# A change to a kernel

A Trainium2 kernel in raw Bass for eight cores. Each change is traced through the code before it is run; then its result is given, and at the end why.

## The inputs

From the reference program:

~~~python
D_MODEL = 1024
BATCH = 1
SEQ = 512
DEPTH = 1
MEM_LEN = 256
MLA_HEADS = 8
MLA_Q_RANK = 256
MLA_KV_RANK = 128
MLA_NOPE = 64
MLA_ROPE = 32
MLA_V = 64
ROPE_THETA = 10000.0
SB_HEADS = 8
SB_HEAD_DIM = 64
X_HEADS = 4
X_HEAD_DIM = 128
D_FF = -(-8 * D_MODEL // (3 * 256)) * 256
Q_BLOCK = 128
EPS = 1e-6
SB_WIDTH = SB_HEADS * SB_HEAD_DIM
IN_SPLITS = (MLA_Q_RANK, MLA_KV_RANK, MLA_ROPE, SB_WIDTH, SB_WIDTH, SB_WIDTH, D_MODEL, D_MODEL)
D_IN = MLA_Q_RANK + MLA_KV_RANK + MLA_ROPE + 3 * SB_WIDTH + 2 * D_MODEL
kernel_name = "hybrid_mla_stickbreaking_gated_block"
_drawn_inputs = setup_inputs
def setup_inputs(seed: int = 0) -> dict:
    key = jax.random.key(seed)
    ks = jax.random.split(key, 24)
    def w(k, shape, fan_in):
        return jax.random.normal(k, shape, jnp.float32) * (fan_in ** -0.5)
    def gain(k, shape):
        return 1.0 + 0.01 * jax.random.normal(k, shape, jnp.float32)
    L = DEPTH
    return {
        "x": jax.random.normal(ks[0], (BATCH, SEQ, D_MODEL), jnp.float32),
        "mem": jax.random.normal(ks[1], (BATCH, MEM_LEN, D_MODEL), jnp.float32),
        "positions": jnp.broadcast_to(jnp.arange(SEQ, dtype=jnp.int32)[None, :], (BATCH, SEQ)),
        "g_mix": gain(ks[2], (L, D_MODEL)),
        "w_in": w(ks[3], (L, D_MODEL, D_IN), D_MODEL),
        "b_gate": 0.01 * jax.random.normal(ks[4], (L, 2, D_MODEL), jnp.float32),
        "g_q_lat": gain(ks[5], (L, MLA_Q_RANK)),
        "w_uq": w(ks[6], (L, MLA_Q_RANK, MLA_HEADS * (MLA_NOPE + MLA_ROPE)), MLA_Q_RANK),
        "g_kv_lat": gain(ks[7], (L, MLA_KV_RANK)),
        "w_ukv": w(ks[8], (L, MLA_KV_RANK, MLA_HEADS * (MLA_NOPE + MLA_V)), MLA_KV_RANK),
        "w_a_proj": w(ks[9], (L, MLA_HEADS * MLA_V, D_MODEL), MLA_HEADS * MLA_V),
        "w_b_proj": w(ks[10], (L, SB_WIDTH, D_MODEL), SB_WIDTH),
        "w_o": w(ks[11], (L, D_MODEL, D_MODEL), D_MODEL),
        "g_x": gain(ks[12], (L, D_MODEL)),
        "g_mem": gain(ks[13], (L, D_MODEL)),
        "w_xq": w(ks[14], (L, D_MODEL, X_HEADS * X_HEAD_DIM), D_MODEL),
        "w_xkv": w(ks[15], (L, D_MODEL, 2 * X_HEADS * X_HEAD_DIM), D_MODEL),
        "w_xo": w(ks[16], (L, X_HEADS * X_HEAD_DIM, D_MODEL), X_HEADS * X_HEAD_DIM),
        "g_ffn": gain(ks[17], (L, D_MODEL)),
        "w_gate": w(ks[18], (L, D_MODEL, D_FF), D_MODEL),
        "w_up": w(ks[19], (L, D_MODEL, D_FF), D_MODEL),
        "w_down": w(ks[20], (L, D_FF, D_MODEL), D_FF),
        "g_final": gain(ks[21], (D_MODEL,)),
    }
def setup_inputs(seed=0):
    import zlib
    import numpy as np
    out = dict(_drawn_inputs(seed))
    spreads = {}
    factors = {'g_mix': 8.0,
     'b_gate': 8.0,
     'g_q_lat': 8.0,
     'g_kv_lat': 8.0,
     'g_x': 8.0,
     'g_mem': 8.0,
     'g_ffn': 8.0,
     'g_final': 5.482}
    for name, (base, spread) in spreads.items():
        noise = np.random.default_rng([zlib.crc32(name.encode()), seed]).standard_normal(out[name].shape)
        drawn = base * np.exp(spread * noise) if base else spread * noise
        out[name] = __import__('jax').numpy.asarray(drawn.astype(out[name].dtype))
    for name, factor in factors.items():
        out[name] = (out[name] * factor).astype(out[name].dtype)
    return out
~~~

## The kernel

This version passes the check below. Parts that the changes do not touch are left out, as marked.

~~~python
from contextlib import ExitStack
import concourse.bass as bass
import numpy as np
from concourse import mybir
from concourse.alu_op_type import AluOpType as ALU
F32 = mybir.dt.float32
F32R = mybir.dt.float32r
I32 = mybir.dt.int32
ACT = mybir.ActivationFunctionType
AX_X = mybir.AxisListType.X
CORES = 8
P = 128
S = 512
OWN = S // CORES
D = 1024
KD = D // P
NT = S // P
MEM = 256
NH, NOPE, ROPE, DV = 8, 64, 32, 64
QK = NOPE + ROPE
QR, KVR = 256, 128
SBD = 64
PAIRS = NH // 2
XH, XD = 4, 128
# ... lines 25 to 30 left out
SB_SCALE = SBD ** -0.5
# ... lines 32 to 34 left out
KB = 1024
C_CQ, C_CKV, C_SBQ = 0, QR, QR + KVR + ROPE
C_SBK, C_SBV = C_SBQ + 512, C_SBQ + 1024
C_G = C_SBV + 512
VC = (KVR + ROPE + 512) // 2
# ... lines 40 to 62 stand in the diff
SLOT += [CYCLE[n % len(CYCLE)] for n in range(U_END - len(SLOT))]
TURN = [SLOT[:u + 1].count(SLOT[u]) for u in range(U_END)]
def build(nc, x, xo, mem, small, ukv, stream, out):
    with ExitStack() as ctx:
# ... lines 67 to 85 left out
        ident, ones = sb("ident", [P, P]), sb("ones", [P, P])
# ... lines 87 to 90 left out
        rs_own, rs_q, rs_x, rs_xs, rs_f = (sb(n, [P, 1]) for n in ("rs_own", "rs_q", "rs_x", "rs_xs", "rs_f"))
        rs_tok, rs_z, ss_c, rs_c = (sb(n, [P, NT]) for n in ("rs_tok", "rs_z", "ss_c", "rs_c"))
# ... lines 93 to 104 left out
        h_own = sb("h_own", [P, KD, OWN])
        cq_sum, cq_t, sq_q = (sb(n, [P, 2, OWN]) for n in ("cq_sum", "cq_t", "sq_q"))
        oa_t, ob_t = sb("oa_t", [P, PAIRS, OWN]), sb("ob_t", [P, PAIRS, OWN])
        xp = sb_at("xp", [P, 2, MEM], F32, at[0])
        sig = sb("sig", [P, 16, OWN])
# ... lines 110 to 112 left out
        act_row = [sb("act_row0", [P, S])]
        spare_rows = [slot_m, slot_m + 2 * KB] + [at[0] + 2 * KB * n for n in range(4)]
        act_row.append(sb("act_row1", [P, S]))
        dve_row = [sb(f"dve_row{n}", [P, S]) for n in range(3)]
# ... lines 117 to 121 left out
        c_raw = sb("c_raw", [P, NT, KVR + ROPE])
        kr_tmp, kr_one, kr = sb("kr_tmp", [P, NT, ROPE]), sb("kr_one", [P, NT, ROPE]), sb("kr", [P, NT, PAIRS, ROPE])
        cn_t, kr_t, q_abs = (sb(n, [P, S]) for n in ("cn_t", "kr_t", "q_abs"))
# ... lines 125 to 128 left out
        cn = sb("cn", [P, NT, KVR])
        sbq_diag = sb("sbq_diag", [P, PAIRS, P])
        w_kv = sb("w_kv", [P, 1024])
        c1 = at[0]
        a0 = region(32 * KB)
        x_t, h_lo = sb_at("x_t", [P, KD, S], F32, a0), sb_at("h_lo", [P, KD, S], F32R, a0)
        h_hi = sb_at("h_hi", [P, KD, S], F32R, a0 + 16 * KB)
        probs, p_t, stick, sp = (sb_at(n, [P, NT, S], F32, a0 + 8 * KB * i) for i, n in enumerate(("probs", "p_t", "stick", "sp")))
# ... lines 137 to 139 left out
        o_lat = sb_at("o_lat", [P, S], F32, a0 + 12 * KB)
        xk, xv = sb_at("xk", [P, XH, MEM], F32, a0), sb_at("xv", [P, 2, S], F32, a0 + 4 * KB)
        b0 = region(16 * KB)
        x_sq = sb_at("x_sq", [P, KD, S], F32, b0)
        sbk, sbv = sb_at("sbk", [P, PAIRS, S], F32, b0), sb_at("sbv", [P, NT, S], F32, b0 + 8 * KB)
        h0 = region(16 * KB)
        w_hi = [sb_at(f"w_hi{s}", [P, 2048], F32R, h0 + 8 * KB * s) for s in range(2)]
        mem_hi = sb_at("mem_hi", [P, KD, MEM], F32R, h0 + 8 * KB)
        f_t = sb_at("f_t", [P, FF // P, OWN], F32, h0 + 8 * KB)
        f_s = [sb_at(f"f_s{n}", [P, 4, OWN], F32, h0 + 14 * KB + KB * n) for n in range(2)]
        mem_t, mem_lo = sb_at("mem_t", [P, KD, MEM], F32, at[0]), sb("mem_lo", [P, KD, MEM], F32R)
# ... lines 151 to 154 left out
        mem_sum = sb("mem_sum", [P, MEM])
        w_raw, w_lo = [], []
# ... lines 157 to 165 left out
        ps = [ctx.enter_context(nc.psum_tensor(f"ps{b}", [P, S], F32)) for b in range(8)]
# ... lines 167 to 170 left out
        small_in, rows_in, xo_in, ukv_in, mem_in, y_out = map(sem, ("small_in", "rows_in", "xo_in", "ukv_in", "mem_in", "y_out"))
        pool_const, masks_ok, zero_ok, memsq_ok, pool_step = map(sem, ("pool_const", "masks_ok", "zero_ok", "memsq_ok", "pool_step"))
        dve_step, act_step = sem("dve_step"), sem("act_step")
        unit_done, stat_mm, rs_ok = sem("unit_done"), sem("stat_mm"), sem("rs_ok")
        hi_ok, lo_ok, sq_sum_ok = sem("hi_ok"), sem("lo_ok"), sem("sq_sum_ok")
        trig_arg, trig_ok = sem("trig_arg"), sem("trig_ok")
        h_own_ok, sq_own_ok, x_sum_ok, x_sq_ok, h_hi_ok, h_ok = map(sem, ("h_own_ok", "sq_own_ok", "x_sum_ok", "x_sq_ok", "h_hi_ok", "h_ok"))
        c_raw_ok, sbv_a_ok, sbv_b_ok, cn_ok, kr_ok, rs_z_ok = map(sem, ("c_raw_ok", "sbv_a_ok", "sbv_b_ok", "cn_ok", "kr_ok", "rs_z_ok"))
        cq_row_ok, cq_mm, cq_sum_ok, cq_t_ok, sq_q_ok = map(sem, ("cq_row_ok", "cq_mm", "cq_sum_ok", "cq_t_ok", "sq_q_ok"))
        qn_row_ok, rope_row_ok, nope_mm, rope_mm, q_diag_ok, q_rope_ok = map(
            sem, ("qn_row_ok", "rope_row_ok", "nope_mm", "rope_mm", "q_diag_ok", "q_rope_ok"))
        kt_mm, cn_t_ok, kr_t_ok, sbk_mm, sbk_ok, q_abs_mm, q_abs_ok = map(
            sem, ("kt_mm", "cn_t_ok", "kr_t_ok", "sbk_mm", "sbk_ok", "q_abs_mm", "q_abs_ok"))
        sbq_row_ok, sbq_mm, sbq_ok = map(sem, ("sbq_row_ok", "sbq_mm", "sbq_ok"))
        s_mm, s_min_ok, e_ok, p_ok, p_t_mm, pt_act_ok, pt_dve_ok = map(
            sem, ("s_mm", "s_min_ok", "e_ok", "p_ok", "p_t_mm", "pt_act_ok", "pt_dve_ok"))
        o_lat_mm, o_lat_ok, uv_mm, oa_ok = map(sem, ("o_lat_mm", "o_lat_ok", "uv_mm", "oa_ok"))
        g_row_ok, g_mm, g_bias_ok, g_exp_ok, sig_ok = map(sem, ("g_row_ok", "g_mm", "g_bias_ok", "g_exp_ok", "sig_ok"))
        z_mm, z_ok, l_ok, sp_ok, sums_ok, w_mm, a_ok, pvb_mm, ob_ok = map(
            sem, ("z_mm", "z_ok", "l_ok", "sp_ok", "sums_ok", "w_mm", "a_ok", "pvb_mm", "ob_ok"))
        mem_stat, mn_ok, mem_hi_ok, mem_lo_ok, xv_ok, xk_ok = map(sem, ("mem_stat", "mn_ok", "mem_hi_ok", "mem_lo_ok", "xv_ok", "xk_ok"))
# ... lines 192 to 200 left out
        def fl(ap):
            return ap.bitcast(F32)
# ... lines 203 to 212 left out
        def tok(t):
            return slice(t * P, (t + 1) * P)
        class Steps:
            def __init__(self, eng, s):
                self.eng, self.sem, self.n = eng, s, 0
            def link(self, ins):
                ins.then_inc(self.sem, 1)
                self.n += 1
                self.eng.wait_ge(self.sem, self.n)
# ... lines 222 to 228 stand in the diff
            def unit(u):
                if SLOT[u] in SLOT[:u]:
                    sp_q.wait_ge(unit_done, max(v for v in range(u) if SLOT[v] == SLOT[u]) + 1)
                elif SLOT[u] >= S_MORE:
                    sp_q.wait_ge(pvb_mm, 2)
                elif SLOT[u] >= S_EARLY:
                    sp_q.wait_ge(uv_mm, 1)
                    sp_q.wait_ge(z_ok, NT)
# ... lines 237 to 243 stand in the diff
                        part = stream[OFFS[u] + i * P * c // 2:OFFS[u] + (i + 1) * P * c // 2]
                        sp_q.dma_start(w_raw[SLOT[u]][:, i * c // 2:(i + 1) * c // 2], part.rearrange("(p c) -> p c", p=P)).then_inc(done, 16)
                    return
                sp_q.dma_start(w_raw[SLOT[u]][:, 0:c], stream[OFFS[u]:OFFS[u + 1]].rearrange("(p c) -> p c", p=P)).then_inc(raw_in[SLOT[u]], 16)
# ... lines 248 to 257 left out
                va_piece(0, k)
            for n in range(2):
# ... lines 260 to 268 stand in the diff
                    sp_q.dma_start(mem_t[:, :, :], mem).then_inc(mem_in, 16)
            for i in range(2):
                f = slice(4 * i, 4 * i + 4)
                sp_q.wait_ge(y_ok, i + 1)
# ... lines 273 to 275 left out
        def _(pe):
            def three(acc, l_hi, l_lo, r_hi, r_lo, start, stop):
                pe.matmul(acc, l_hi, r_hi, start=start, stop=False)
                pe.matmul(acc, l_hi, r_lo, start=False, stop=False)
                return pe.matmul(acc, l_lo, r_hi, start=False, stop=stop)
            def by_depth(u, acts, bank, n, k_first=0, kts=4, start=True, stop=True):
                arrived(pe, u)
                w = w_raw[SLOT[u]]
                for kk in range(kts):
                    half = slice(kk % 2 * OWN, (kk % 2 + 1) * OWN)
                    last = pe.matmul(ps[bank][half, 0:n], acts[:, k_first + kk, :], w[:, kk * n:(kk + 1) * n],
                                     start=start and kk < 2, stop=stop and kk >= kts - 2)
                last.then_inc(unit_done, 1)
# ... lines 289 to 291 left out
            def by_columns(u, acts, bank, k_first, start, stop, n=S):
                arrived(pe, u)
                w = w_raw[SLOT[u]]
                kts = 2048 // (2 * n)
                for kk in range(kts):
                    for i in range(2):
                        c = (2 * kk + i) * n
                        last = pe.matmul(ps[bank][i * OWN:(i + 1) * OWN, 0:n], acts[:, k_first + kk, :], w[:, c:c + n],
                                         start=start and kk == 0, stop=stop and kk == kts - 1)
                last.then_inc(unit_done, 1)
# ... lines 302 to 318 left out
            def row_sums(bank, n):
                pe.wait_ge(sq_sum_ok, n)
                for half in range(2):
                    last = pe.matmul(ps[bank][half * OWN:(half + 1) * OWN, 0:1], sq_sum[:, :], ones[:, 0:1], start=True, stop=True)
                last.then_inc(stat_mm, 1)
# ... lines 324 to 329 left out
            def flip(bank, row, n):
                for k in range(n):
                    last = pe.transpose(ps[bank][:, tok(k)], row[:, tok(k)], ident[:, :])
                return last
            def values(s, first):
# ... lines 335 to 341 stand in the diff
                        if not first and k == 0:
                            pe.wait_ge(c_raw_ok, t + 1)
                            pe.wait_ge(sbv_a_ok, t + 1)
                        last = three(ps[t][:, 0:VC], h_hi[:, k, tok(t)], h_lo[:, k, tok(t)],
                                     w_hi[HI_SLOT[s]][:, c], w_lo[SLOT[u]][:, c], k == 0, k == KD - 1)
                last.then_inc(unit_done, 1)
# ... lines 348 to 354 left out
            pe.wait_ge(pool_const, 1)
            pe.wait_ge(x_sum_ok, 1)
# ... lines 357 to 379 stand in the diff
                pe.wait_ge(lo_ok, split_count(s))
                for n in range(first, first + steps):
                    h, k = n // KD, n % KD
                    c = slice((h * KD + k) * P, (h * KD + k + 1) * P)
                    last = three(ps[bank][:, h * MEM:(h + 1) * MEM], w_hi[HI_SLOT[s]][:, c], w_lo[SLOT[u]][:, c],
                                 mem_hi[:, k, :], mem_lo[:, k, :], k == 0, k == KD - 1)
                if first + steps == 2 * KD:
# ... lines 387 to 395 stand in the diff
                if first + steps == 2 * KD:
# ... lines 397 to 402 stand in the diff
                c = k * NH * QK
                w = w_raw[SLOT[U_UQ]]
# ... lines 405 to 411 left out
            last.then_inc(kt_mm, 1)
            pe.wait_ge(kr_ok, 2)
            pe.wait_ge(sbv_b_ok, 2)
# ... lines 415 to 476 stand in the diff
                    last = pe.matmul(ps[t][:, tok(i)], sbk[:, i, tok(t)], sbq_diag[:, i, :], start=i == 0, stop=True, skip_group_check=True)
# ... lines 478 to 484 stand in the diff
            pe.wait_ge(oa_ok, 2)
            by_columns(U_A, oa_t, 4, 0, True, False)
# ... lines 487 to 507 left out
            def values_product(n, t, pairs):
                for i in pairs:
                    bank = 6 if i < 2 else 3
# ... lines 511 to 615 left out
        def _(act):
            steps = Steps(act, act_step)
            def inv_rms(dst, src, size):
                steps.link(act.activation(dst, src, ACT.Ln, scale=1.0 / size, bias=eps_c[0:dst.shape[0], :]))
                act.activation(dst, dst, ACT.Exp, scale=-0.5).then_inc(rs_ok, 1)
# ... lines 621 to 627 stand in the diff
                else:
# ... lines 629 to 635 stand in the diff
            act.preload_act_table_set("natural_log_exp_and_others")
            act.wait_ge(pool_const, 1)
            act.activation(tri_r[:, :], neg_tri[:, :], ACT.Copy).then_inc(tri_ok, 1)
            act.activation(ones_r[:, :], neg_ones[:, :], ACT.Copy).then_inc(tri_ok, 1)
            act.wait_ge(small_in, 16)
            for k in range(KD):
                act.wait_ge(x_in[X_CHUNK[k]], 16)
# ... lines 643 to 667 stand in the diff
            act.preload_act_table_set("natural_log_exp_and_others")
            act.wait_ge(cq_sum_ok, 1)
            act.activation(sq_q[:, :, :], cq_sum[:, :, :], ACT.Square).then_inc(sq_q_ok, 1)
            act.wait_ge(stat_mm, 3)
# ... lines 672 to 722 stand in the diff
            def sums_hi(n):
                act.wait_ge(sums_ok, n + 1)
                act.activation(after_hi[n][:, :], sp_after[n][:, :], ACT.Copy).then_inc(after_hi_ok, 1)
# ... lines 726 to 742 left out
            for n, t in enumerate((3, 2, 1, 0)):
                act.wait_ge(w_mm, n + 1)
                act.activation(stick[:, t, :], ps[t][:, :], ACT.Exp).then_inc(a_ok, 1)
                if n == 1:
                    act.wait_ge(unit_done, U_A + 2)
                    for i in range(2):
# ... lines 749 to 754 stand in the diff
            def squares(src, ready, done):
# ... lines 756 to 796 left out
        def _(pool):
# ... lines 798 to 805 left out
            steps.link(pool.memset(neg_tri[:, :], -1.0))
            pool.affine_select(out=neg_tri[:, :], in_=neg_tri[:, :], compare_op=ALU.is_ge, fill=0.0, base=0,
# ... lines 808 to 814 stand in the diff
            for t in range(NT):
                pool.tensor_scalar(mask_sb[:, t, :], par[:, R_QROW:R_QROW + OWN], par[:, R_KI + t:R_KI + t + 1], NEG, ALU.is_le, ALU.mult).then_inc(masks_ok, 1)
            pool.wait_ge(mem_in, 16)
            steps.link(pool.tensor_tensor(mem_sum[:, :], mem_t[:, 0, :], mem_t[:, 0, :], ALU.mult))
            for k in range(1, KD):
                steps.link(pool.tensor_tensor(mem_sq[:, :], mem_t[:, k, :], mem_t[:, k, :], ALU.mult))
                last = pool.tensor_tensor(mem_sum[:, :], mem_sum[:, :], mem_sq[:, :], ALU.add)
                if k < KD - 1:
                    steps.link(last)
            last.then_inc(memsq_ok, 1)
# ... lines 825 to 833 stand in the diff
            dve.memset(ones[:, :], 1.0).then_inc(warm_ok, 1)
# ... lines 835 to 839 left out
            for k in range(KD):
                dve.wait_ge(h_hi_ok, k + 1)
                if k:
# ... lines 843 to 863 stand in the diff
            a, tn = ang[:, :, :], turns[:, :, :]
            steps.link(dve.tensor_copy(pos_f[:, :], par[:, R_POS:R_POS + NT + 1].bitcast(I32)))
            steps.link(dve.tensor_tensor(a, par[:, R_FREQ:R_FREQ + ROPE].unsqueeze(1).to_broadcast([P, NT + 1, ROPE]),
                                         pos_f[:, :].unsqueeze(2).to_broadcast([P, NT + 1, ROPE]), ALU.mult))
            for unit in (4096.0, 1.0):
                steps.link(dve.tensor_scalar(tn, a, 1.0 / (2 * np.pi * unit), magic, ALU.mult, ALU.add))
                steps.link(dve.tensor_scalar(tn, tn, magic, unit, ALU.subtract, ALU.mult))
                for c in (c1, c2, c3):
                    steps.link(dve.scalar_tensor_tensor(out=a, in0=tn, scalar=-c, in1=a, op0=ALU.mult, op1=ALU.add))
            pi32 = 3.1415925
# ... lines 874 to 890 stand in the diff
                dve.tensor_tensor(tmp(h, ROPE), src(0, h), trig(sin_t, h, ROPE), ALU.mult)
# ... lines 892 to 894 left out
            dve.wait_ge(c_raw_ok, NT)
            rope(kr_one[:, :, :], lambda i, j: kr_tmp[:, :, i:j], lambda i, j: c_raw[:, :, KVR + i:KVR + j],
                 lambda tr, i, j: tr[:, 0:NT, i:j]).then_inc(kr_ok, 1)
# ... lines 898 to 927 stand in the diff
            diagonal(sbq_diag, 7, sbq_ok)
            dve.wait_ge(rs_ok, 5)
            for k in range(KD):
# ... lines 931 to 939 stand in the diff
                dve.tensor_tensor_reduce(out=probs[:, i, :], in0=ps[i][:, :], in1=mask_mla[:, :], scale=-MLA_SCALE, scalar=3.0e38,
                                         op0=ALU.add, op1=ALU.min, accum_out=stat[:, i:i + 1]).then_inc(s_min_ok, 1)
            dve.wait_ge(e_ok, PAIRS)
# ... lines 943 to 959 stand in the diff
                                         in1=mask_sb[:, t:t + 1, :].to_broadcast([P, NH, OWN]), op0=ALU.mult, op1=ALU.add).then_inc(z_ok, 1)
# ... lines 961 to 977 left out
            def sums_lo(n):
                dve.wait_ge(after_hi_ok, n + 1)
                dve.wait_ge(sums_ok, 2)
                dve.tensor_tensor(after_lo[n][:, :], sp_after[n][:, :], fl(after_hi[n][:, :]), ALU.subtract).then_inc(after_lo_ok, 1)
            softplus(0)
# ... lines 983 to 989 stand in the diff
            soft_lo(1)
# ... lines 991 to 1003 left out
            for g, bank in enumerate((6, 3)):
                dve.wait_ge(pvb_mm, g + 1)
                for half in range(2):
                    r = slice(half * OWN, (half + 1) * OWN)
# ... lines 1008 to 1013 stand in the diff
                dve.tensor_tensor(m_t[:, f, :], m_t[:, f, :], m_a[:, f, :], ALU.add).then_inc(m_ok, 1)
            split_lo(9)
            def residual(n, new, old, banks, added, h, row, done=None):
                for i, f in halves(n):
                    dve.tensor_tensor(new[:, f, :], cut(banks[i], 4), old[:, f, :], ALU.add).then_inc(added, 1)
                    dve.wait_ge(added, i + 1)
                    ins = dve.tensor_tensor(h[:, f, :], new[:, f, :], gain(row + 4 * i, 4), ALU.mult)
# ... lines 1021 to 1056 left out
def kernel(x, mem, positions, g_mix, w_in, b_gate, g_q_lat, w_uq, g_kv_lat, w_ukv, w_a_proj, w_b_proj, w_o, g_x, g_mem,
# ... lines 1058 to 1063 left out
    w_in, w_uq, w_ukv, w_xkv = (_np.asarray(w)[0] for w in (w_in, w_uq, w_ukv, w_xkv))
# ... lines 1065 to 1068 left out
    def by_k(w, per):
        r = rows(w)
        return [r[:, k:k + per, :].reshape(P, -1) for k in range(0, r.shape[1], per)]
    def by_tile(w):
        r = rows(w).reshape(P, KD, -1, P).transpose(0, 2, 1, 3)
        return [r[:, m:m + 2].reshape(P, -1) for m in range(0, r.shape[1], 2)]
    def blocks(w, n=S):
        return [w[:, c:c + n] for c in range(0, w.shape[1], n)]
    def by_sides(w):
        tiles = blocks(w, P)
        return by_k(cat(tiles[0::2] + tiles[1::2], 1), 2048 // w.shape[1])
    v_cols = cat([w_in[:, C_CKV:C_SBQ], w_in[:, C_SBV:C_G]], 1)
    uq = w_uq.reshape(QR, NH, QK)
# ... lines 1082 to 1090 stand in the diff
    assert [u.shape[1] for u in units] == [c for _, c in UNITS]
    pieces = [units[s][:, k0 * VC:k1 * VC] for s in range(2) for k0, k1 in V_PIECES[s]]
# ... lines 1093 to 1121 left out
~~~

## The check

Each version is built for the chip and then run in the instruction-level simulator with its race detector on. The run must end, and the outputs must be finite and agree with the reference within bounds. A version can fail by a data race, a semaphore race, a deadlock, NaN or inf, wrong values, a read of memory that it has not written, or a refusal by the build. The simulator fills memory that was never written with NaN and refuses most reads of bytes that still belong to an earlier tile.

## Change 1, to the kernel above

~~~diff
--- before.py
+++ after.py
@@ -40,23 +40,22 @@
 VREST = VC - KVR - ROPE
 R_MIX, R_X, R_MEM, R_FFN, R_FINAL, R_BIAS, R_Q = 0, 8, 16, 24, 32, 40, 56
 R_FREQ, R_QI, R_KI, R_POS, R_QROW, R_KROW, R_KV, R_END = 58, 90, 91, 95, 100, 164, 676, 804
-UNITS = ([("va", 4 * VC)] * 2 + [("cq", KD * QR)] + [("vb", 4 * VC)] + [("gate", 2048)] * 4 + [("vb", 4 * VC)]
-         + [("sbq", 2048)] * 2 + [("uq", 2 * NH * QK)] + [("sbk", 2048)] * 2 + [("gate", 2048)] * 4 + [("xk", 2048), ("xv", 2048)]
+UNITS = ([("va", 4 * VC)] * 2 + [("cq", KD * QR), ("sbk", 2048)] + [("vb", 4 * VC)] * 2 + [("sbq", 2048)] * 2
+         + [("uq", 2 * NH * QK), ("sbk", 2048)] + [("gate", 2048)] * 8 + [("xk", 2048), ("xv", 2048)]
          + [("a", 2048)] * 2 + [("b", 2048)] * 2 + [("xk", 2048)] + [("wo", 2048)] * 4 + [("xq", 2048)] * 2 + [("xv", 2048)]
          + [("xo", 2048)] * 2 + [("ffn", 2048)] * 22 + [("down", 2048)] * 11)
-(U_CQ, U_SBQ, U_UQ, U_SBK, U_XK, U_XV, U_A, U_B, U_XK2, U_WO, U_XQ, U_XV2, U_XO, U_F, U_DN, U_END) = (
-    2, 9, 11, 12, 18, 19, 20, 22, 24, 25, 29, 31, 32, 34, 56, 67)
-U_G = (4, 5, 6, 7, 14, 15, 16, 17)
+(U_CQ, U_SBK1, U_VB, U_SBQ, U_UQ, U_SBK2, U_G, U_XK, U_XV, U_A, U_B, U_XK2, U_WO, U_XQ, U_XV2, U_XO, U_F, U_DN, U_END) = (
+    2, 3, 4, 6, 8, 9, 10, 18, 19, 20, 22, 24, 25, 29, 31, 32, 34, 56, 67)
 OFFS = [0]
 for _name, _cols in UNITS:
     OFFS.append(OFFS[-1] + P * _cols)
-SPLIT = (0, 1, 3, 8, 12, 13, U_XK, U_XV, U_XK2, U_XV2)
-PIECES = 4
+SPLIT = (0, 1, U_SBK1, U_VB, U_VB + 1, U_SBK2, U_XK, U_XV, U_XK2, U_XV2)
+PIECES = (4, 4, 2, 1, 1, 2, 1, 2, 1, 1)
 WARM, FILL = 13, 6
 X_CHUNKS = ((0, 1), (1, 2), (2, 3), (3, 4), (4, 6), (6, 8))
 X_CHUNK = [c for c, (k0, k1) in enumerate(X_CHUNKS) for _ in range(k0, k1)]
 V_PIECES = (((0, 1), (1, 2), (2, 3), (3, 4)), ((0, 2), (2, 4)))
-HI_SLOT = [n % 2 if SPLIT[n] < U_XK else 0 for n in range(len(SPLIT))]
+HI_SLOT = (0, 1, 0, 1, 0, 0, 0, 0, 0, 0)
 RING, S_X, S_M, S_H, S_SCORES, S_EARLY, S_MORE, SLOTS = 7, 7, 8, 9, 10, 12, 14, 18
 CYCLE = [4, 5, 6, 10, 11, 0, 12, 13, 1, 2, 3, 14, 15, 16, 17]
 SLOT = [u % S_H for u in range(U_XK)] + list(range(S_M)) + [S_H, 10, 11, 0, 12, 13, 1, 2, 3, 14, 15, 16, 17]
@@ -222,7 +221,7 @@
         def arrived(eng, u):
             eng.wait_ge(raw_in[SLOT[u]], 16 * TURN[u])
         def split_count(s, piece=0):
-            return s * PIECES + piece + 1 if s < 2 else 2 * PIECES + s - 1
+            return sum(PIECES[:s]) + piece + 1
         block = ctx.enter_context(nc.Block())
         @block.sync
         def _(sp_q):
@@ -237,7 +236,7 @@
                 elif SLOT[u] >= S_SCORES:
                     sp_q.wait_ge(s_min_ok, PAIRS)
                 elif SLOT[u] == S_H:
-                    sp_q.wait_ge(unit_done, U_G[-1] + 1)
+                    sp_q.wait_ge(unit_done, U_XK)
                 c = UNITS[u][1]
                 if u == U_END - 1:
                     for i, done in enumerate((last_in, raw_in[SLOT[u]])):
@@ -260,9 +259,11 @@
                 x_chunk(4 + n)
                 va_piece(1, n)
             sp_q.dma_start(xo_t[:, :, :], xo).then_inc(xo_in, 16)
-            for u in range(2, U_END):
+            unit(U_SBK1)
+            unit(U_CQ)
+            for u in range(U_VB, U_END):
                 unit(u)
-                if u == SPLIT[2]:
+                if u == U_VB + 1:
                     sp_q.dma_start(par[:, R_QROW:R_END], small[:, R_QROW:R_END]).then_inc(rows_in, 16)
                 if u == U_SBQ:
                     sp_q.dma_start(w_kv[:, :], ukv).then_inc(ukv_in, 16)
@@ -335,7 +336,7 @@
                 u = SPLIT[s]
                 for kk in range(4):
                     pe.wait_ge(lo_ok, split_count(s, kk))
-                    k = s % 2 * 4 + kk
+                    k = (s if first else s - 3) * 4 + kk
                     pe.wait_ge(h_ok, k + 1)
                     c = slice(kk * VC, (kk + 1) * VC)
                     for t in range(NT):
@@ -357,23 +358,28 @@
             for t in range(NT):
                 last = pe.matmul(ps[7][:, t:t + 1], x_sq[:, 0, tok(t)], ones[:, 0:1], start=True, stop=True)
             last.then_inc(stat_mm, 1)
+            def sb_keys(s, m, bank):
+                u = SPLIT[s]
+                pe.wait_ge(lo_ok, split_count(s, m))
+                for k in range(KD):
+                    c = slice((m * KD + k) * P, (m * KD + k + 1) * P)
+                    last = three(ps[bank][:, :], w_hi[HI_SLOT[s]][:, c], w_lo[SLOT[u]][:, c], h_hi[:, k, :], h_lo[:, k, :],
+                                 k == 0, k == KD - 1)
+                last.then_inc(unit_done if m else sbk_mm, 1)
+            sb_keys(2, 0, 4)
+            row_sums(6, 1)
             pe.wait_ge(h_own_ok, 1)
-            by_depth(U_CQ, h_own, 5, QR, 0, KD)
-            values(2, False)
-            row_sums(6, 1)
-            by_columns(U_G[0], h_own, 4, 0, True, False)
-            by_columns(U_G[1], h_own, 4, 2, False, False)
-            pe.wait_ge(rs_ok, 2)
+            pe.wait_ge(rs_ok, 1)
+            by_depth(U_CQ, h_own, 7, QR, 0, KD)
+            sb_keys(2, 1, 5)
             pe.wait_ge(cq_row_ok, 1)
             flip(7, act_row[0], 2).then_inc(cq_mm, 1)
-            by_columns(U_G[2], h_own, 4, 4, False, False)
-            by_columns(U_G[3], h_own, 4, 6, False, True)
             values(3, False)
-            pe.wait_ge(cq_sum_ok, 1)
-            pe.wait_ge(g_row_ok, 1)
-            flip(7, dve_row[2], 4).then_inc(g_mm, 1)
             pe.wait_ge(sq_q_ok, 1)
+            pe.wait_ge(rs_ok, 2)
             statistic(6, 9, sq_q, 2)
+            values(4, False)
+            pe.wait_ge(sbk_ok, 1)
             pair(U_SBQ, h_own, 4)
             def mem_keys(s, bank, first=0, steps=2 * KD):
                 u = SPLIT[s]
@@ -387,9 +393,10 @@
                     last.then_inc(unit_done, 1)
             def mem_values(s, bank, first=0, steps=2 * KD):
                 u = SPLIT[s]
-                pe.wait_ge(lo_ok, split_count(s))
                 for n in range(first, first + steps):
                     t, k = n // KD, n % KD
+                    if t == 0:
+                        pe.wait_ge(lo_ok, split_count(s, k * PIECES[s] // KD))
                     c = slice(k * 256, (k + 1) * 256)
                     last = three(ps[bank][:, t * 256:(t + 1) * 256], mem_hi[:, k, tok(t)], mem_lo[:, k, tok(t)],
                                  w_hi[HI_SLOT[s]][:, c], w_lo[SLOT[u]][:, c], k == 0, k == KD - 1)
@@ -397,6 +404,7 @@
                     last.then_inc(unit_done, 1)
             pe.wait_ge(cq_t_ok, 1)
             pe.wait_ge(rs_ok, 4)
+            pe.wait_ge(sbk_ok, 2)
             arrived(pe, U_UQ)
             for k in range(2):
                 half = slice(k * OWN, (k + 1) * OWN)
@@ -415,62 +423,56 @@
             for t in range(NT):
                 last = pe.transpose(ps[1][:, tok(t)], kr[:, t, :, :], ident[:, :])
             last.then_inc(kt_mm, 1)
-            def sb_keys(u, s, m, bank):
-                pe.wait_ge(lo_ok, split_count(s))
-                for k in range(KD):
-                    c = slice((m * KD + k) * P, (m * KD + k + 1) * P)
-                    last = three(ps[bank][:, :], w_hi[HI_SLOT[s]][:, c], w_lo[SLOT[u]][:, c], h_hi[:, k, :], h_lo[:, k, :],
-                                 k == 0, k == KD - 1)
-                last.then_inc(unit_done if m else sbk_mm, 1)
+            pe.wait_ge(qn_row_ok, 1)
+            flip(7, act_row[1], 4).then_inc(nope_mm, 1)
             pe.wait_ge(sbv_b_ok, 3)
-            sb_keys(U_SBK, 4, 0, 2)
-            pe.wait_ge(qn_row_ok, 1)
-            pe.wait_ge(g_bias_ok, 1)
-            flip(7, act_row[1], 4).then_inc(nope_mm, 1)
-            pe.wait_ge(rope_row_ok, 1)
-            flip(6, dve_row[0], 2).then_inc(rope_mm, 1)
-            pe.wait_ge(sbv_b_ok, 4)
-            sb_keys(U_SBK, 4, 1, 3)
-            pe.wait_ge(kr_t_ok, 1)
-            pe.wait_ge(memsq_ok, 1)
-            pe.matmul(ps[1][:, 0:MEM], ones[:, :], mem_sum[:, :], start=True, stop=True).then_inc(mem_stat, 1)
+            sb_keys(5, 0, 2)
             pe.wait_ge(q_diag_ok, 2)
             pe.wait_ge(ukv_in, 16)
             for i in range(PAIRS):
                 last = pe.matmul(ps[5][:, tok(i)], w_kv[:, tok(i)], q_diag[:, i, :], start=True, stop=True)
             last.then_inc(q_abs_mm, 1)
+            pe.wait_ge(rope_row_ok, 1)
+            flip(6, dve_row[0], 2).then_inc(rope_mm, 1)
             pe.wait_ge(sbq_row_ok, 1)
             flip(7, dve_row[1], 4).then_inc(sbq_mm, 1)
-            pe.wait_ge(q_rope_ok, 1)
-            sb_keys(U_SBK + 1, 5, 0, 4)
-            sb_keys(U_SBK + 1, 5, 1, 6)
+            pe.wait_ge(kr_t_ok, 1)
+            pe.wait_ge(memsq_ok, 1)
+            pe.matmul(ps[1][:, 0:MEM], ones[:, :], mem_sum[:, :], start=True, stop=True).then_inc(mem_stat, 1)
+            pe.wait_ge(sbv_b_ok, 4)
+            sb_keys(5, 1, 3)
             pe.wait_ge(q_abs_ok, 1)
             pe.wait_ge(cn_t_ok, 1)
             pe.wait_ge(rs_ok, 5)
+            pe.wait_ge(q_rope_ok, 1)
             for i in range(PAIRS):
                 if i >= 2:
-                    pe.wait_ge(sbk_ok, i - 1)
+                    pe.wait_ge(sbk_ok, i + 1)
                 pe.matmul(ps[i][:, :], q_abs[:, tok(i)], cn_t[:, :], start=True, stop=False)
             for i in range(PAIRS):
                 r = slice(i * ROPE, (i + 1) * ROPE)
                 pe.matmul(ps[i][:, :], q_rope[r, :, :], kr_t[r, :], start=False, stop=True).then_inc(s_mm, 1)
             for j in range(4):
-                by_columns(U_G[4 + j], h_own, 5, 2 * j, j == 0, j == 3)
+                by_columns(U_G + j, h_own, 4, 2 * j, j == 0, j == 3)
             pe.wait_ge(p_ok, PAIRS)
             for t in range(NT):
                 for i in range(PAIRS):
                     last = pe.transpose(ps[t][:, tok(i)], probs[:, i, tok(t)], ident[:, :])
                 last.then_inc(p_t_mm, 1)
             pe.wait_ge(sbq_ok, 2)
+            pe.wait_ge(g_row_ok, 1)
+            flip(7, dve_row[2], 4).then_inc(g_mm, 1)
+            for j in range(4):
+                by_columns(U_G + 4 + j, h_own, 5, 2 * j, j == 0, j == 3)
+            pe.wait_ge(mem_lo_ok, 1)
+            mem_keys(6, 6)
+            pe.wait_ge(g_bias_ok, 1)
             pe.wait_ge(g_row_ok, 2)
             flip(7, dve_row[2], 4).then_inc(g_mm, 1)
-            pe.wait_ge(mem_lo_ok, 1)
-            mem_keys(6, 5)
             pe.wait_ge(pt_act_ok, 2)
             pe.wait_ge(pt_dve_ok, 2)
-            pe.wait_ge(sbk_ok, 4)
             for t in range(NT):
-                last = pe.matmul(ps[6][:, :], cn[:, t, :], p_t[:, t, :], start=t == 0, stop=t == NT - 1)
+                last = pe.matmul(ps[5][:, :], cn[:, t, :], p_t[:, t, :], start=t == 0, stop=t == NT - 1)
             last.then_inc(o_lat_mm, 1)
             for t in (3, 2, 1, 0):
                 for i in range(PAIRS):
@@ -478,7 +480,7 @@
                 last.then_inc(z_mm, 1)
             pe.wait_ge(o_lat_ok, 1)
             for i in range(PAIRS):
-                last = pe.matmul(ps[6][:, tok(i)], w_kv[:, S + i * P:S + (i + 1) * P], o_lat[:, tok(i)], start=True, stop=True)
+                last = pe.matmul(ps[5][:, tok(i)], w_kv[:, S + i * P:S + (i + 1) * P], o_lat[:, tok(i)], start=True, stop=True)
             last.then_inc(uv_mm, 1)
             pe.wait_ge(g_bias_ok, 2)
             mem_values(7, 7)
@@ -621,7 +623,7 @@
                 steps.rs += 1
                 act.wait_ge(rs_ok, steps.rs)
             steps.rs = 0
-            def split_hi(s, pieces=1, piece=0):
+            def split_hi(s, piece=0):
                 u = SPLIT[s]
                 if s < 2 and piece < V_PIECES[s][-1][0]:
                     act.wait_ge(va_in[s][[k0 <= piece < k1 for k0, k1 in V_PIECES[s]].index(True)], 16)
@@ -629,7 +631,7 @@
                     arrived(act, u)
                 if HI_SLOT[s] in HI_SLOT[:s]:
                     act.wait_ge(unit_done, max(SPLIT[n] for n in range(s) if HI_SLOT[n] == HI_SLOT[s]) + 1)
-                c = UNITS[u][1] // pieces
+                c = UNITS[u][1] // PIECES[s]
                 part = slice(piece * c, (piece + 1) * c)
                 act.activation(w_hi[HI_SLOT[s]][:, part], w_raw[SLOT[u]][:, part], ACT.Copy).then_inc(hi_ok, 1)
             act.dma_start(par[:, 0:R_QROW], small[:, 0:R_QROW]).then_inc(small_in, 16)
@@ -643,25 +645,31 @@
                 act.activation(h_hi[:, k, :], x_t[:, k, :], ACT.Copy, scale=par[:, R_MIX + k:R_MIX + k + 1]).then_inc(h_hi_ok, 1)
                 if k:
                     act.activation(x_sq[:, k, :], x_t[:, k, :], ACT.Square).then_inc(x_sq_ok, 1)
-                split_hi(k // PIECES, PIECES, k % PIECES)
+                split_hi(k // 4, k % 4)
             act.wait_ge(xo_in, 16)
             act.activation(sq[:, :, :], xo_t[:, :, :], ACT.Square).then_inc(sq_own_ok, 1)
             act.wait_ge(pool_const, 1)
-            split_hi(2)
+            split_hi(2, 0)
+            split_hi(2, 1)
             act.wait_ge(stat_mm, 1)
             inv_rms(rs_tok[:, :], ps[7][:, 0:NT], D)
             act.wait_ge(unit_done, 2)
             for t in range(NT):
                 act.wait_ge(c_raw_ok, t + 1)
                 act.activation(sbv[:, t, 0:VREST], ps[t][:, KVR + ROPE:VC], ACT.Copy, scale=rs_tok[:, t:t + 1]).then_inc(sbv_a_ok, 1)
+            split_hi(3)
+            for t in range(NT):
+                steps.link(act.activation(act_row[1][:, 0:KVR], c_raw[:, t, 0:KVR], ACT.Square, accum_out=ss_c[:, t:t + 1]))
+            act.wait_ge(sbk_mm, 1)
+            act.activation(sbk[:, 0, :], ps[4][:, :], ACT.Copy).then_inc(sbk_ok, 1)
             act.wait_ge(stat_mm, 2)
             inv_rms(rs_own[:, :], ps[6][:, 0:1], D)
+            inv_rms(rs_c[:, :], ss_c[:, :], KVR)
             act.wait_ge(unit_done, U_CQ + 1)
-            act.activation(act_row[0][:, 0:QR], ps[5][:, 0:QR], ACT.Copy, scale=rs_own[:, :]).then_inc(cq_row_ok, 1)
-            for t in range(NT):
-                steps.link(act.activation(act_row[1][:, 0:KVR], c_raw[:, t, 0:KVR], ACT.Square, accum_out=ss_c[:, t:t + 1]))
-            inv_rms(rs_c[:, :], ss_c[:, :], KVR)
-            split_hi(3)
+            act.activation(act_row[0][:, 0:QR], ps[7][:, 0:QR], ACT.Copy, scale=rs_own[:, :]).then_inc(cq_row_ok, 1)
+            act.wait_ge(unit_done, U_SBK1 + 1)
+            act.activation(sbk[:, 1, :], ps[5][:, :], ACT.Copy).then_inc(sbk_ok, 1)
+            split_hi(4)
             act.wait_ge(trig_arg, 1)
             act.activation(sin_t[:, :, :], ang[:, :, :], ACT.Sin).then_inc(trig_ok, 1)
             act.activation(cos_t[:, :, :], turns[:, :, :], ACT.Sin, bias=half_pi_c).then_inc(trig_ok, 1)
@@ -672,51 +680,50 @@
             inv_rms(rs_q[:, :], ps[6][:, 9:10], QR)
             def rest_out(t):
                 act.activation(sbv[:, t, VREST:S], ps[t][:, 0:VC], ACT.Copy, scale=rs_tok[:, t:t + 1]).then_inc(sbv_b_ok, 1)
-            act.wait_ge(unit_done, SPLIT[3] + 1)
+            act.wait_ge(unit_done, U_VB + 2)
             rest_out(0)
             rest_out(1)
-            split_hi(4)
+            split_hi(5, 0)
+            rest_out(2)
+            rest_out(3)
+            split_hi(5, 1)
             act.wait_ge(unit_done, U_UQ + 1)
             act.activation(act_row[1][:, :], ps[5][:, :], ACT.Copy, scale=rs_q[:, :]).then_inc(qn_row_ok, 1)
-            rest_out(2)
-            rest_out(3)
-            split_hi(5)
             act.wait_ge(kt_mm, 1)
             act.activation(cn_t[:, :], ps[0][:, :], ACT.Copy).then_inc(cn_t_ok, 1)
-            act.wait_ge(sbk_mm, 1)
-            act.activation(sbk[:, 0, :], ps[2][:, :], ACT.Copy).then_inc(sbk_ok, 1)
-            act.wait_ge(unit_done, U_SBK + 1)
-            act.activation(sbk[:, 1, :], ps[3][:, :], ACT.Copy).then_inc(sbk_ok, 1)
+            act.wait_ge(sbk_mm, 2)
+            act.activation(sbk[:, 2, :], ps[2][:, :], ACT.Copy).then_inc(sbk_ok, 1)
             act.wait_ge(q_abs_mm, 1)
+            act.activation(q_abs[:, :], ps[5][:, :], ACT.Copy).then_inc(q_abs_ok, 1)
             act.wait_ge(mem_stat, 1)
-            act.activation(q_abs[:, :], ps[5][:, :], ACT.Copy).then_inc(q_abs_ok, 1)
             inv_rms(rs_mem[:, :], ps[1][:, 0:MEM], D)
-            split_hi(6)
-            act.wait_ge(sbk_mm, 2)
-            act.activation(sbk[:, 2, :], ps[4][:, :], ACT.Copy).then_inc(sbk_ok, 1)
-            act.wait_ge(unit_done, U_SBK + 2)
-            act.activation(sbk[:, 3, :], ps[6][:, :], ACT.Copy).then_inc(sbk_ok, 1)
+            act.wait_ge(unit_done, U_SBK2 + 1)
+            act.activation(sbk[:, 3, :], ps[3][:, :], ACT.Copy).then_inc(sbk_ok, 1)
             def keys_out(u, n, bank):
                 act.wait_ge(unit_done, u + 1)
                 act.activation(xk[:, 2 * n:2 * n + 2, :], ps[bank][:, :].rearrange("p (h n) -> p h n", h=2), ACT.Copy).then_inc(xk_ok, 1)
             def values_out(u, n, bank):
                 act.wait_ge(unit_done, u + 1)
                 act.activation(xv[:, :, 256 * n:256 * (n + 1)], ps[bank][:, :].rearrange("p (t n) -> p t n", t=2), ACT.Copy).then_inc(xv_ok, 1)
-            act.wait_ge(mn_ok, 1)
-            act.activation(mem_hi[:, :, :], mem_t[:, :, :], ACT.Copy).then_inc(mem_hi_ok, 1)
             for i in range(PAIRS):
                 act.wait_ge(s_min_ok, i + 1)
                 act.activation(probs[:, i, :], probs[:, i, :], ACT.Exp, bias=stat[:, i:i + 1], scale=-1.0,
                                accum_out=stat[:, 4 + i:5 + i]).then_inc(e_ok, 1)
+            act.wait_ge(mn_ok, 1)
+            act.activation(mem_hi[:, :, :], mem_t[:, :, :], ACT.Copy).then_inc(mem_hi_ok, 1)
+            split_hi(6)
             for t in range(2):
                 act.wait_ge(p_t_mm, t + 1)
                 act.activation(p_t[:, t, :], ps[t][:, :], ACT.Copy).then_inc(pt_act_ok, 1)
-            act.wait_ge(g_bias_ok, 2)
-            act.activation(sig[:, :, :], sig[:, :, :], ACT.Exp, scale=-1.0).then_inc(g_exp_ok, 1)
-            keys_out(U_XK, 0, 5)
-            split_hi(7)
+            def gate_exp(g):
+                act.wait_ge(g_bias_ok, g + 1)
+                act.activation(sig[:, KD * g:KD * (g + 1), :], sig[:, KD * g:KD * (g + 1), :], ACT.Exp, scale=-1.0).then_inc(g_exp_ok, 1)
+            gate_exp(0)
+            keys_out(U_XK, 0, 6)
+            split_hi(7, 0)
+            split_hi(7, 1)
             act.wait_ge(o_lat_mm, 1)
-            act.activation(o_lat[:, :], ps[6][:, :], ACT.Copy).then_inc(o_lat_ok, 1)
+            act.activation(o_lat[:, :], ps[5][:, :], ACT.Copy).then_inc(o_lat_ok, 1)
             def soft_hi(n):
                 act.wait_ge(sp_ok, n + 1)
                 act.activation(sp_hi[3 - n][:, :], sp[:, 3 - n, :], ACT.Copy).then_inc(sp_hi_ok, 1)
@@ -749,6 +756,7 @@
                         c = slice(i * 256, (i + 1) * 256)
                         act.activation(act_row[0][:, c], ps[4][:, c], ACT.Copy).then_inc(row_ok, 1)
             split_hi(8)
+            gate_exp(1)
             def square(i, src, ready, done):
                 act.wait_ge(ready, i + 1)
                 act.activation(sq[:, 4 * i:4 * i + 4, :], src[:, 4 * i:4 * i + 4, :], ACT.Square).then_inc(done, 1)
@@ -808,7 +816,6 @@
                                pattern=[[-1, P]], channel_multiplier=1).then_inc(pool_const, 1)
             pool.memset(q_diag[:, :, :], 0.0).then_inc(zero_ok, 1)
             pool.memset(sbq_diag[:, :, :], 0.0).then_inc(zero_ok, 1)
-            pool.wait_ge(cn_ok, NT)
             pool.wait_ge(small_in, 16)
             pool.wait_ge(rows_in, 16)
             pool.tensor_scalar(mask_mla[:, :], par[:, R_KROW:R_KROW + S], par[:, R_QI:R_QI + 1], NEG, ALU.is_gt, ALU.mult).then_inc(masks_ok, 1)
@@ -825,9 +832,9 @@
         @block.vector
         def _(dve):
             steps = Steps(dve, dve_step)
-            def split_lo(s, pieces=1, piece=0):
+            def split_lo(s, piece=0):
                 u = SPLIT[s]
-                c = UNITS[u][1] // pieces
+                c = UNITS[u][1] // PIECES[s]
                 part = slice(piece * c, (piece + 1) * c)
                 dve.wait_ge(hi_ok, split_count(s, piece))
                 dve.tensor_tensor(w_lo[SLOT[u]][:, part], w_raw[SLOT[u]][:, part], fl(w_hi[HI_SLOT[s]][:, part]), ALU.subtract).then_inc(lo_ok, 1)
@@ -843,21 +850,23 @@
                     dve.wait_ge(x_sq_ok, k)
                 dve.scalar_tensor_tensor(out=h_lo[:, k, :], in0=x_t[:, k, :], scalar=par[:, R_MIX + k:R_MIX + k + 1],
                                          in1=fl(h_hi[:, k, :]), op0=ALU.mult, op1=ALU.subtract).then_inc(h_ok, 1)
-                split_lo(k // PIECES, PIECES, k % PIECES)
+                split_lo(k // 4, k % 4)
                 if k >= 2:
                     steps.link(square_sum(k - 1))
             square_sum(KD - 1).then_inc(x_sum_ok, 1)
+            split_lo(2, 0)
+            split_lo(2, 1)
             dve.wait_ge(xo_in, 16)
             dve.tensor_tensor(h_own[:, :, :], xo_t[:, :, :], gain(R_MIX, KD), ALU.mult).then_inc(h_own_ok, 1)
             def add_squares(ready, n):
                 dve.wait_ge(ready, n)
                 dve.reduce_sum(sq_sum[:, :], sq[:, :, :].rearrange("p k n -> p n k"), AX_X).then_inc(sq_sum_ok, 1)
-            split_lo(2)
             dve.wait_ge(rs_ok, 1)
             dve.wait_ge(unit_done, 2)
             for t in range(NT):
                 dve.tensor_scalar(c_raw[:, t, :], ps[t][:, 0:KVR + ROPE], rs_tok[:, t:t + 1], None, ALU.mult).then_inc(c_raw_ok, 1)
             add_squares(sq_own_ok, 1)
+            split_lo(3)
             c1, c2 = 6.28125, 0.0019350051879882812
             c3 = float(2 * np.pi - c1 - c2)
             magic = 1.5 * 2.0 ** 23
@@ -874,17 +883,16 @@
             steps.link(dve.tensor_scalar(a, a, pi32, -pi32, ALU.min, ALU.max))
             dve.scalar_tensor_tensor(out=tn, in0=a, scalar=-1.0, in1=a, op0=ALU.mult, op1=ALU.min).then_inc(trig_arg, 1)
             def gate_row(g):
-                dve.wait_ge(unit_done, U_G[4 * g + 3] + 1)
+                dve.wait_ge(unit_done, U_G + 4 * g + 4)
                 dve.tensor_scalar(dve_row[2][:, :], ps[4 + g][:, :], rs_own[:, :], None, ALU.mult).then_inc(g_row_ok, 1)
             def gate_bias(g):
                 dve.wait_ge(g_mm, g + 1)
                 dve.tensor_tensor(sig[:, KD * g:KD * (g + 1), :], cut(7, KD), gain(R_BIAS + KD * g, KD), ALU.add).then_inc(g_bias_ok, 1)
-            dve.wait_ge(rs_ok, 2)
-            split_lo(3)
             dve.wait_ge(cq_mm, 1)
             dve.reduce_sum(cq_sum[:, :, :], halves_of(7, 2), AX_X).then_inc(cq_sum_ok, 1)
             dve.wait_ge(cq_sum_ok, 1)
             dve.tensor_tensor(cq_t[:, :, :], cq_sum[:, :, :], gain(R_Q, 2), ALU.mult).then_inc(cq_t_ok, 1)
+            split_lo(4)
             def rope(out, tmp, src, trig):
                 h = ROPE // 2
                 dve.tensor_tensor(tmp(0, h), src(h, ROPE), trig(sin_t, 0, h), ALU.mult)
@@ -898,30 +906,30 @@
             dve.wait_ge(kr_ok, 1)
             dve.tensor_copy(kr[:, :, :, :], kr_one[:, :, :].unsqueeze(2).to_broadcast([P, NT, PAIRS, ROPE])).then_inc(kr_ok, 1)
             dve.wait_ge(rs_ok, 3)
+            dve.wait_ge(rows_in, 16)
             for t in range(NT):
                 dve.scalar_tensor_tensor(out=cn[:, t, :], in0=c_raw[:, t, 0:KVR], scalar=rs_c[:, t:t + 1],
                                          in1=par[:, R_KV:R_KV + KVR], op0=ALU.mult, op1=ALU.mult).then_inc(cn_ok, 1)
-            gate_row(0)
-            gate_bias(0)
-            split_lo(4)
+            dve.tensor_scalar(rs_z[:, :], rs_tok[:, :], SB_SCALE, None, ALU.mult).then_inc(rs_z_ok, 1)
+            split_lo(5, 0)
+            dve.wait_ge(unit_done, U_SBQ + 2)
+            dve.tensor_scalar(dve_row[1][:, :], ps[4][:, :], rs_own[:, :], None, ALU.mult).then_inc(sbq_row_ok, 1)
+            split_lo(5, 1)
             dve.wait_ge(rs_ok, 4)
             dve.wait_ge(unit_done, U_UQ + 1)
             steps.link(dve.tensor_scalar(dve_row[2][:, 0:NH * ROPE], ps[6][:, 0:NH * ROPE], rs_q[:, :], None, ALU.mult))
             heads = [t[:, 0:NH * ROPE].rearrange("p (h d) -> p h d", h=NH) for t in (dve_row[0], rope_tmp, dve_row[2])]
             rope(heads[0], lambda i, j: heads[1][:, :, i:j], lambda i, j: heads[2][:, :, i:j],
                  lambda tr, i, j: tr[:, NT:NT + 1, i:j].to_broadcast([P, NH, j - i])).then_inc(rope_row_ok, 1)
-            dve.tensor_scalar(dve_row[1][:, :], ps[4][:, :], rs_own[:, :], None, ALU.mult).then_inc(sbq_row_ok, 1)
             def diagonal(dst, bank, done):
                 for half in range(2):
                     r = slice(half * OWN, (half + 1) * OWN)
                     dve.reduce_sum(dst[r, :, r], halves_of(bank, PAIRS, r), AX_X).then_inc(done, 1)
-            dve.tensor_scalar(rs_z[:, :], rs_tok[:, :], SB_SCALE, None, ALU.mult).then_inc(rs_z_ok, 1)
-            dve.wait_ge(kt_mm, 2)
-            dve.tensor_copy(kr_t[:, :], ps[1][:, :]).then_inc(kr_t_ok, 1)
-            split_lo(5)
             dve.wait_ge(zero_ok, 2)
             dve.wait_ge(nope_mm, 1)
             diagonal(q_diag, 7, q_diag_ok)
+            dve.wait_ge(kt_mm, 2)
+            dve.tensor_copy(kr_t[:, :], ps[1][:, :]).then_inc(kr_t_ok, 1)
             dve.wait_ge(rope_mm, 1)
             dve.reduce_sum(q_rope[:, :, :], halves_of(6, 2), AX_X).then_inc(q_rope_ok, 1)
             dve.wait_ge(sbq_mm, 1)
@@ -931,9 +939,6 @@
                 last = dve.scalar_tensor_tensor(out=mem_t[:, k, :], in0=mem_t[:, k, :], scalar=par[:, R_MEM + k:R_MEM + k + 1],
                                                 in1=rs_mem[:, :], op0=ALU.mult, op1=ALU.mult)
             last.then_inc(mn_ok, 1)
-            split_lo(6)
-            dve.wait_ge(mem_hi_ok, 1)
-            dve.tensor_tensor(mem_lo[:, :, :], mem_t[:, :, :], fl(mem_hi[:, :, :]), ALU.subtract).then_inc(mem_lo_ok, 1)
             dve.wait_ge(masks_ok, NT + 1)
             for i in range(PAIRS):
                 dve.wait_ge(s_mm, i + 1)
@@ -943,17 +948,27 @@
             steps.link(dve.reciprocal(stat[:, 8:12], stat[:, 4:8]))
             for i in range(PAIRS):
                 dve.tensor_scalar(probs[:, i, :], probs[:, i, :], stat[:, 8 + i:9 + i], None, ALU.mult).then_inc(p_ok, 1)
-            gate_row(1)
+            dve.wait_ge(mem_hi_ok, 1)
+            dve.tensor_tensor(mem_lo[:, :, :], mem_t[:, :, :], fl(mem_hi[:, :, :]), ALU.subtract).then_inc(mem_lo_ok, 1)
+            gate_row(0)
             for t in range(2, NT):
                 dve.wait_ge(p_t_mm, t + 1)
                 dve.tensor_copy(p_t[:, t, :], ps[t][:, :]).then_inc(pt_dve_ok, 1)
+            gate_bias(0)
+            split_lo(6)
+            def sigmoid(g):
+                half = sig[:, KD * g:KD * (g + 1), :]
+                dve.wait_ge(g_exp_ok, g + 1)
+                steps.link(dve.tensor_scalar(half, half, 1.0, None, ALU.add))
+                steps.link(dve.reciprocal(half, half))
+            sigmoid(0)
+            gate_row(1)
             gate_bias(1)
-            dve.wait_ge(g_exp_ok, 1)
-            steps.link(dve.tensor_scalar(sig[:, :, :], sig[:, :, :], 1.0, None, ALU.add))
-            steps.link(dve.reciprocal(sig[:, :, :], sig[:, :, :]))
-            split_lo(7)
+            split_lo(7, 0)
             dve.wait_ge(rs_z_ok, 1)
             for n, t in enumerate((3, 2, 1, 0)):
+                if n == 2:
+                    split_lo(7, 1)
                 dve.wait_ge(z_mm, n + 1)
                 z = ps[t][:, :].rearrange("p (h n) -> p h n", h=NH)
                 dve.scalar_tensor_tensor(out=z, in0=z, scalar=rs_z[:, t:t + 1],
@@ -983,7 +998,7 @@
             dve.wait_ge(uv_mm, 1)
             for half in range(2):
                 r = slice(half * OWN, (half + 1) * OWN)
-                dve.tensor_copy(oa_t[r, :, :], ps[6][r, :].rearrange("p (i n) -> p i n", i=PAIRS)[:, :, r]).then_inc(oa_ok, 1)
+                dve.tensor_copy(oa_t[r, :, :], ps[5][r, :].rearrange("p (i n) -> p i n", i=PAIRS)[:, :, r]).then_inc(oa_ok, 1)
             softplus(1)
             soft_lo(0)
             softplus(2)
@@ -1008,6 +1023,7 @@
                     dve.tensor_copy(ob_t[r, 2 * g:2 * g + 2, :],
                                     ps[bank][r, 0:2 * P].rearrange("p (i n) -> p i n", i=2)[:, :, r]).then_inc(ob_ok, 1)
             split_lo(8)
+            sigmoid(1)
             dve.wait_ge(m_a_ok, 2)
             for i, f in halves(2):
                 steps.link(dve.tensor_tensor(m_t[:, f, :], cut((7, 6)[i], 4), sig[:, KD + 4 * i:KD + 4 * i + 4, :], ALU.mult))
@@ -1082,9 +1098,10 @@
     uq = cat([uq[:, :, :NOPE].reshape(QR, -1)] + [uq[:, i::2, NOPE:].reshape(QR, -1) for i in range(2)], 1)
     x_keys = by_tile(w_xkv[:, :XH * XD])
     x_values = [by_k(w, KD) for w in blocks(w_xkv[:, XH * XD:], 256)]
-    gates, vb = by_sides(w_in[:, C_G:C_G + D]) + by_sides(w_in[:, C_G + D:]), by_k(v_cols[:, VC:], 4)
-    units = (by_k(v_cols[:, :VC], 4) + by_k(w_in[:, :QR], KD) + vb[:1] + gates[:4] + vb[1:]
-             + by_k(w_in[:, C_SBQ:C_SBK], 4) + by_k(uq, 2) + by_tile(w_in[:, C_SBK:C_SBV]) + gates[4:] + x_keys[:1] + x_values[0]
+    sb_keys = by_tile(w_in[:, C_SBK:C_SBV])
+    units = (by_k(v_cols[:, :VC], 4) + by_k(w_in[:, :QR], KD) + sb_keys[:1] + by_k(v_cols[:, VC:], 4)
+             + by_k(w_in[:, C_SBQ:C_SBK], 4) + by_k(uq, 2) + sb_keys[1:]
+             + by_sides(w_in[:, C_G:C_G + D]) + by_sides(w_in[:, C_G + D:]) + x_keys[:1] + x_values[0]
              + by_sides(w_a) + by_sides(w_b) + x_keys[1:] + by_sides(w_o) + by_sides(w_xq) + x_values[1] + by_sides(w_xo)
              + [u for g, v in zip(blocks(w_gate, FB), blocks(w_up, FB)) for u in by_k(cat([g, v], 1), 1024 // g.shape[1])]
              + by_sides(w_down[:-4 * P]) + [u for w in blocks(w_down[-4 * P:]) for u in by_sides(w)])
~~~

### Trace

1. Hunks in order.
   - Unit table: SB keys become units 3 and 9, `vb` 4 and 5, gates 10..17. `SPLIT` becomes (0, 1, 3, 4, 5, 9, 18, 19, 24, 31), `PIECES` a tuple (4, 4, 2, 1, 1, 2, 1, 2, 1, 1), `HI_SLOT` a literal.
   - `split_count` becomes a prefix sum plus `piece + 1`.
   - Sync queue: slot 9 waits `unit_done` 18; unit 3 is loaded before unit 2; `rows_in` follows unit 5.
   - `values`: `k` base is `s` or `s - 3`.
   - PE: `sb_keys(2, ...)` into banks 4 and 5, CQ in bank 7, two `values` calls, new waits; `mem_values` waits per piece; `sb_keys(5, ...)` into banks 2 and 3; gates in banks 4 and 5; `mem_keys(6, 6)`; latent output in bank 5.
   - ScalarE: `split_hi` by piece, reordered copies, `gate_exp`.
   - Pool: the `cn_ok` wait goes.
   - VectorE: `split_lo` by piece, reordered work, `sigmoid`, oa from bank 5.
   - Host: unit order.

2. Unit table against host order. Two va, cq, sbk, vb, vb, sbq, sbq, uq, sbk, eight gates, xk, xv gives 20 units, so `U_A` = 20 holds. The host list has `sb_keys[:1]` after cq, then both vb blocks, sbq, uq, `sb_keys[1:]` and the gates, in the same order. This closes.

3. Does `unit_done` still count units in index order, although unit 3 arrives first and its first half is multiplied first? `sb_keys` ends with `last.then_inc(unit_done if m else sbk_mm, 1)`, so m = 0 leaves `unit_done` alone. CQ brings it to 3, `sb_keys(2, 1, 5)` to 4, `values(3)` to 5 and `values(4)` to 6. The order holds.

4. High-part slots. s = 2 takes slot 0 and waits `unit_done` 1; s = 3 takes slot 1 and waits 2; s = 4 takes slot 0 and waits `SPLIT[2] + 1` = 4; s = 5 takes slot 0 and waits `SPLIT[4] + 1` = 6. Each is the last reader of that buffer, so reuse is ordered. The last one matters below: no part of split 5 is written before `values(4)` has finished.

5. The counts for `lo_ok`. `split_lo` increments once per call, in VectorE order: eight for s = 0 and 1, then `split_lo(2, 0)` = 9, `split_lo(2, 1)` = 10, `split_lo(3)` = 11, `split_lo(4)` = 12, `split_lo(5, 0)` = 13, `split_lo(5, 1)` = 14. The prefix sums give 0, 4, 8, 10, 11, 12, 14, so `split_count(3)` = 11 and `split_count(4)` = 12. The producer side agrees, and `dve.wait_ge(hi_ok, split_count(s, piece))` uses piece 0 for s = 3.

6. Consumers of `split_count`. `sb_keys(2, m)` waits 9 and 10, correct. `mem_values(7)` waits `split_count(7, k * 2 // 8)` = 16 for k = 0..3 and 17 for k = 4..7, correct for two pieces. `mem_values` on a one-piece split adds 0. `mem_keys` uses the default 0, which suits the one-piece splits 6 and 8.

7. What does `values` ask for? Its line is unchanged: `for kk in range(4): pe.wait_ge(lo_ok, split_count(s, kk))`.
   - s = 0: 1, 2, 3, 4. s = 1: 5, 6, 7, 8. Both have four pieces.
   - s = 3, one piece: kk = 0 waits 10 + 0 + 1 = 11, kk = 1 waits 12, kk = 2 waits 13, kk = 3 waits 14.
   - The old body ignored `piece` for s >= 2 and returned `2 * PIECES + s - 1`, so the same four trips all waited for one count. The new body adds kk.

8. Can 13 arrive while PE stands inside `values(3, False)` at kk = 2? The 13th increment is `split_lo(5, 0)`, which waits `hi_ok` 13, from ScalarE's `split_hi(5, 0)`. ScalarE's order before it is: `split_hi(4)`, the Sin calls, `sq_q`, `act.wait_ge(stat_mm, 3)`, `inv_rms(rs_q...)`, `act.wait_ge(unit_done, U_VB + 2)`, `rest_out(0)`, `rest_out(1)`. The `stat_mm` count is 1 from bank 7, 2 from `row_sums(6, 1)`, and 3 from `statistic(6, 9, sq_q, 2)`, which PE issues after `values(3, False)`. ScalarE therefore stops at `stat_mm` 3. Behind that it would need `unit_done` 6, which comes from `values(4)`, and `split_hi(5, 0)` asks for the same 6.

9. Could another path raise `lo_ok`? The other low-part increments go to `h_ok`, `after_lo_ok` and `mem_lo_ok`; `soft_lo`'s body is not printed, but it is called after the scores, far behind `split_lo(5, 0)` on the VectorE queue. VectorE reaches `split_lo(4)`, giving 12, then stops no later than `split_lo(5, 0)`: `hi_ok` stays at 12. The cycle is closed: PE needs `lo_ok` 13, VectorE needs `hi_ok` 13, ScalarE needs `stat_mm` 3, PE must finish `values(3)` first. The Trainium skill's page Debugging Trainium Hangs names an unsatisfiable set of semaphore waits as a usual cause of a hang.

10. Does anything stop the run before this? PE's earlier path: `sb_keys(2, 0, 4)` needs `lo_ok` 9, whose `split_hi(2, 0)` needs `unit_done` 1. `row_sums(6, 1)` needs `sq_sum_ok` 1, which VectorE gives after c_raw, fed by `rs_ok` 1 and `unit_done` 2. CQ writes bank 7 after `pe.wait_ge(rs_ok, 1)`, so ScalarE's read of `ps[7][:, 0:NT]` is over. `flip(7, ...)` follows `cq_row_ok`, after ScalarE's read of CQ. `sbk[:, 0, :]` overlays `x_sq`, but PE waited `x_sum_ok` and ScalarE waited `stat_mm` 1, so those bytes are dead. No earlier race shows.

11. Remaining places, briefly. Bank 4 is rewritten by sbq after `sbk_ok` 1 and by gate 0 after `sbq_row_ok`; bank 5 by uq after `sbk_ok` 2, by gate 1 after `q_abs_ok`, by the latent output after `g_row_ok` 2. Bank 6 takes `mem_keys` after `q_rope_ok`. These close. The allocation of `w_lo` (slot 5 is newly split) and the mask placement behind the removed `cn_ok` wait are in left-out lines, so neither is judged.

12. Weighing: the printed waits form a cycle on every schedule, reached in the second `vb` stage, before any output is stored. The possible build trouble over hidden `w_lo` slots has no printed evidence. The forecast is a deadlock, with PE standing at the third trip of `values(3, False)`, waiting for `lo_ok` 13 while it holds 12.

Verdict before the run: it deadlocks (chance of passing: 3 in 100).

### Result

The version deadlocked.

~~~text
DeadlockException: Deadlock detected!
simulate(): machine quiescent with 10 timeline(s) still parked — deadlock:
  Core 0: PE waits for DVE, DVE waits for ACT, ACT waits for PE.
  Core 0: PE is stuck at I-577 (EventSemaphore, just before kernel.py:279): lo_ok (Sem147) is 12 and must be >= 13. DVE I-2113 (TensorTensor, kernel.py:840) would add 1, but DVE is stuck at it; 6 more instructions would add to it.
  Core 0: DVE is stuck at I-2113 (TensorTensor, kernel.py:840): hi_ok (Sem146) is 12 and must be >= 13. ACT I-1747 (Activation, kernel.py:636) would add 1, but comes 6 instructions after I-1738, where ACT is stuck; 6 more instructions would add to it.
  Core 0: ACT is stuck at I-1738 (Activation, kernel.py:621): stat_mm (Sem144) is 2 and must be >= 3. PE I-609 (Matmult, kernel.py:328) would add 1, but comes 30 instructions after I-577, where PE is stuck; 2 more instructions would add to it.
  Core 0: PL is stuck at I-2374 (EventSemaphore, just after kernel.py:828): barrier_Pool_Activation_PE_DVE_SP_gather (Sem96) is 0 and must be >= 4. ACT I-2365 (Drain, just after kernel.py:622) would add 1, but comes 109 instructions after I-1738, where ACT is stuck; 3 m
~~~

## Trying a fix

Step 7 of the trace found this. In `values(3, False)` the trip kk = 2 asks for `lo_ok` 13, which the message shows stuck at 12, although split 3 has one piece and is ready at 11. DVE's `hi_ok` 13 and ACT's `stat_mm` 3 follow as in steps 8 and 9.

~~~diff
--- before.py
+++ after.py
@@ -336,5 +336,5 @@
                 u = SPLIT[s]
                 for kk in range(4):
-                    pe.wait_ge(lo_ok, split_count(s, kk))
+                    pe.wait_ge(lo_ok, split_count(s, kk * PIECES[s] // 4))
                     k = (s if first else s - 3) * 4 + kk
                     pe.wait_ge(h_ok, k + 1)
~~~

Splits 0 and 1 keep their counts 1 to 8; split 3 now waits for 11 and split 4 for 12 on all four trips, so PE reaches `statistic(6, 9, sq_q, 2)` and frees ACT. The other callers already match `PIECES`. The edit adds no count or space. What remains is whatever the stop hid: placement of the masks, `mem_t` or low parts in left-out lines, loaded or written earlier than before. The printed waits further on close, so a pass is more likely than not. Chance of passing: 77 in 100.

The patched version passed the check.

The run confirms that the deadlock is gone and that no second fault stood behind it under the check; the patched version was not run on a chip. The patch cures the fault: each trip waits for the low part it reads. It adds no order and gives up no part of the change. The other printed callers of `split_count` already match `PIECES`. The forecast's risks about placement rested on left-out lines, and none showed.

## Why change 1 failed

The deciding rule comes from the code: a wait must ask for an increment that does not itself depend on the waiting engine getting past it. Before the change, `split_count` ignored `piece` for `s >= 2`, so `values` could pass `kk` for a one-piece split without harm. These are real semaphore waits, so a chip would hang too (not run); the Trainium skill's debugging page lists unsatisfiable waits as a cause of hangs.

The trace in hindsight. The forecast of the deadlock was right. Step 7 decided it by running the four trips for one-piece split 3; steps 8 and 9 closed the cycle. One phrase proved false: step 12 puts the hang in the second `vb` stage, but `values(3, False)`, which the same step names, works on unit 4, the first of the two `vb` units. `values(4, False)` would have asked for 12 to 15 on the same line, which the trace did not list; the patch mends both calls. Step 9 left `soft_lo`'s unprinted body aside and relied on its place in the VectorE queue. Step 11 left `w_lo` allocation and mask placement unjudged; the failing version got past the build, and the patched version, which differs only in the wait, settles both for the check.

To carry over. When a helper that turns a piece index into a semaphore count stops ignoring that index for some cases, recompute every caller's argument for those cases, and trace whether the increment it now names can come while the waiting engine still stands at the wait.
